# A change to a kernel

A Trainium2 kernel in raw Bass. Each change is traced through the code before it is run; then its result is given, and at the end why.

## The inputs

From the reference program:

~~~python
D_MODEL = 1024
BATCH = 1
SEQ = 512
DEPTH = 1
HGRN_KDIM = 128
HGRN_VDIM = 128
HGRN_HEADS = D_MODEL // HGRN_KDIM
HGRN_WIDTH = HGRN_HEADS * HGRN_KDIM
GLA_CHUNK = 64
SG_CHUNK = 128
SG_GROUP_CH = 128
SG_GROUPS = D_MODEL // SG_GROUP_CH
SG_WIDTH = SG_GROUPS * SG_GROUP_CH
IN_SPLITS = (HGRN_WIDTH, HGRN_WIDTH, HGRN_WIDTH, HGRN_WIDTH, HGRN_WIDTH,
             SG_WIDTH, SG_WIDTH, SG_WIDTH, D_MODEL, D_MODEL)
IN_WIDTH = 5 * HGRN_WIDTH + 3 * SG_WIDTH + 2 * D_MODEL
RMS_EPS = 1e-6
LN_EPS = 1e-5
LB_FLOOR = 1e-20
CHUNK = 64
MIX_WIDTH = D_MODEL
POOL_WIDTH = MIX_WIDTH // 2
POOL_WINDOWS = (2, 4, 8, 16)
POOL_GROUP = POOL_WIDTH // len(POOL_WINDOWS)
ATTN_HEADS = 8
HEAD_DIM = (MIX_WIDTH - POOL_WIDTH) // ATTN_HEADS
ATTN_WIDTH = ATTN_HEADS * HEAD_DIM
IDX_HEADS = 8
IDX_DIM = 64
TOPK_MAX = 256
Q_BLOCK = 128
ROPE_THETA = 10000.0
MEM_TOKENS = 256
MEM_HEADS = 4
MEM_HEAD_DIM = 128
MEM_WIDTH = MEM_HEADS * MEM_HEAD_DIM
N_GROUPS = 4
EXPERTS_PER_GROUP = 8
def setup_inputs(seed=0):
    out = dict(first_inputs(seed))
    for name, value in second_inputs(seed + 1).items():
        if name != "x":
            out[name + "_2"] = value
    return out
def setup_inputs(seed=0):
    import zlib
    import numpy as np
    out = dict(_drawn_inputs(seed))
    spreads = {}
    factors = {'ln_b': 3.783,
     'q_norm_2': 5.612,
     'k_norm_2': 4.76,
     'idx_k_norm_2': 3.475,
     'xattn_norm_2': 5.247,
     'mem_norm_2': 4.311,
     'xattn_q_norm_2': 5.267,
     'xattn_k_norm_2': 7.776,
     'router_group_b_2': 19.16,
     'router_expert_b_2': 35.247,
     'ffn_norm_2': 8.0}
    for name, (base, spread) in spreads.items():
        noise = np.random.default_rng([zlib.crc32(name.encode()), seed]).standard_normal(out[name].shape)
        drawn = base * np.exp(spread * noise) if base else spread * noise
        out[name] = __import__('jax').numpy.asarray(drawn.astype(out[name].dtype))
    for name, factor in factors.items():
        out[name] = (out[name] * factor).astype(out[name].dtype)
    return out
~~~

## The kernel

This version passes the check below. Parts that the changes do not touch are left out, as marked.

~~~python
import math
from contextlib import ExitStack
import numpy as np
import concourse.bass as bass
from concourse import mybir
ALU = mybir.AluOpType
ACT = mybir.ActivationFunctionType
AX_X = mybir.AxisListType.X
F32 = mybir.dt.float32
I32 = mybir.dt.int32
P = 128
T = 512
# ... lines 13 to 25 left out
MEM = 256
# ... lines 27 to 73 left out
    slot, before = UG_SLOT[unit]
# ... lines 75 to 96 left out
class Core:
# ... lines 98 to 112 left out
        runs = []
        for n in sorted(h.num for h in self.held):
            if runs and runs[-1][1] == n:
                runs[-1][1] = n + 1
            else:
                runs.append([n, n + 1])
        with self.nc.Block() as block:
            @block.gpsimd
            def _(pool):
                for a, b in runs:
                    pool.sem_clear(range(a, b))
        self.scope.close()
        self.scope, self.held = ExitStack(), []
    def slot(self, j):
        return self.W[:, j, :].rearrange("p (k c) -> p k c", c=P)
    def first_tiles(self, name, slots, kt=KT):
        def issue(sp, free):
            for i, j in enumerate(slots):
                free(j)
                sp.dma_start(self.W[:, j, 0:kt * P], self.dram[name][i]).then_inc(self.w_in[j], 16)
        return issue
    def first_group(self, name, n):
        def issue(sp, free):
            for j in range(n):
                free(j)
                sp.dma_start(self.W[:, j, :], self.dram[name][0:1, :, j, :].rearrange("h p c -> p (h c)"))\
                    .then_inc(self.w_in[j], 16)
        return issue
    def whole(self, name, base, n, c):
        def issue(sp, free):
            free(base + n - 1)
            sp.dma_start(self.wide(base, n, c), self.dram[name].rearrange("p (k c) -> p k c", c=c))\
                .then_inc(self.w_in[base], 16)
        return issue
    def place(self, i):
        def quarters(t):
            return t[:].rearrange("p k t -> p (k t)").rearrange("p (s c) -> p s c", c=KT * P)
        if i < 6:
            j = (0, 4, 8, 8, 0, 4)[i]
            return (self.W2 if i < 3 else self.W)[:, j:j + 4, :]
        return (self.W3[:], quarters(self.xT), quarters(self.hT), self.W4[:], quarters(self.x_rows))[i - 6]
    def as_gate_up(self, i):
        return self.place(i).rearrange("p s c -> p (s c)").rearrange("p (x k c) -> p x k c", x=2, c=2 * FF)
    def as_down(self, i):
        return self.place(i).rearrange("p s c -> p (s c)").rearrange("p (x f c) -> p x f c", x=2, c=D)
    def load_gate_up(self, sp, i, pair, h):
        src = self.dram["w_gu"][bass.ds(pair, 1), :, h, :].rearrange("x p c -> p (x c)").rearrange("p (s c) -> p s c", c=KT * P)
        sp.dma_start(self.place(i), src).then_inc(self.place_in[i], 16)
    def load_down(self, sp, i, pair):
        src = self.dram["w_dn"][bass.ds(pair, 1)].rearrange("x p c -> p (x c)").rearrange("p (s c) -> p s c", c=KT * P)
        sp.dma_start(self.place(i), src).then_inc(self.place_in[i], 16)
    def load_down_halves(self, sp, i, pair):
        src = self.dram["w_dn"][pair].rearrange("p (x f c) -> p x f c", x=2, c=D)
        for half, loaded in enumerate((self.last_half, self.place_in[i])):
            cols = slice(half * 512, half * 512 + 512)
            sp.dma_start(self.as_down(i)[:, :, :, cols], src[:, :, :, cols]).then_inc(loaded, 16)
    def load_part(self, sp, c):
        kind, u, h = PARTS[c]
        if kind == "g":
            self.load_gate_up(sp, c % PLACES, u, h)
        elif u == PAIRS - 1:
            self.load_down_halves(sp, c % PLACES, u)
        else:
            self.load_down(sp, c % PLACES, u)
    def first_parts(self, sp, free):
        for c in range(4):
            self.load_part(sp, c)
    def wide(self, j, n, c):
        return self.W[:, j:j + n, :].rearrange("p s c -> p (s c)").rearrange("p (k c) -> p k c", c=c)
def load_constants(core, ctx):
    nc = core.nc
    core.ones = ctx.enter_context(nc.sbuf_tensor("ones", [P, P], F32))
    core.ident = ctx.enter_context(nc.sbuf_tensor("ident", [P, P], F32))
    core.cols = ctx.enter_context(nc.sbuf_tensor("cols", [P, NCOLS], F32))
    core.eps = ctx.enter_context(nc.sbuf_tensor("eps", [P, 3], F32))
    core.spare = ctx.enter_context(nc.sbuf_tensor("spare", [P, 4], F32))
    core.xT = ctx.enter_context(nc.sbuf_tensor("xT", [P, KT, T], F32))
    core.hT = ctx.enter_context(nc.sbuf_tensor("hT", [P, KT, T], F32))
def col(core, name, k=0):
    c = COLS[name] + k
    return core.cols[:, c:c + 1]
def opening_stage(core, lead, rs, ahead):
    nc, dram, xT, hT = core.nc, core.dram, core.xT, core.hT
    PIECES = 4
    with ExitStack() as ctx:
        sq = ctx.enter_context(nc.sbuf_tensor("op_sq", [P, 2, T], F32))
        acc = ctx.enter_context(nc.sbuf_tensor("op_acc", [P, T], F32))
        pp = ctx.enter_context(nc.psum_tensor("op_p", [P, 2, 512], F32))
        total = ctx.enter_context(nc.psum_tensor("op_p_sum", [P, 512], F32))
        cols_in, ident_in, weighted, sq_done, acc_done, sum_done, rs_ready, lead_done, made = (core.sem("op_" + n) for n in (
            "cols", "ident", "weighted", "squares", "squares_added", "sum", "rs", "lead", "constants"))
        x_in = [core.sem("op_x") for _ in range(PIECES)]
        w0 = list(core.w_n)
        with nc.Block() as block:
            @block.sync
            def _(sp):
                sp.dma_start(core.cols[:], dram["cols"][:]).then_inc(cols_in, 16)
                for issue in ahead:
                    issue(sp, lambda j: None)
                sp.dma_start(core.ident[:], dram["ident"][:]).then_inc(ident_in, 16)
                sp.wait_ge(ident_in, 16)
            @block.tensor
            def _(pe):
                for n in range(2):
                    pe.wait_ge(core.w_in[n], w0[n] + 16)
                    for k in range(KT):
                        if n == 0:
                            pe.wait_ge(weighted, k + 1)
                        last = nc.tensor.matmul(pp[:, n, :], core.slot(n)[:, k, :], hT[:, k, :], start=(k == 0),
                                                stop=(k == KT - 1))
                        if (n, k) == (1, 3):
                            pe.wait_ge(made, 1)
                            pe.wait_ge(acc_done, KT)
                            nc.tensor.matmul(total[:], core.ones[:], acc[:], start=True, stop=True).then_inc(sum_done, 1)
                    last.then_inc(lead_done, 1)
            @block.scalar
            def _(act):
                n = KT // PIECES
                for i in range(PIECES):
                    act.dma_start(xT[:, n * i:n * i + n, :], dram["xT"][:, n * i:n * i + n, :]).then_inc(x_in[i], 16)
                nc.scalar.preload_act_table_set(LN_EXP)
                for k in range(KT):
                    act.wait_ge(x_in[k // n], 16)
                    if k >= 2:
                        act.wait_ge(acc_done, k - 1)
                    nc.scalar.activation(sq[:, k % 2], xT[:, k], ACT.Square).then_inc(sq_done, 1)
                act.wait_ge(sum_done, 1)
                nc.scalar.activation(rs, total[:], ACT.Ln, bias=core.eps[:, 0:1], scale=1.0 / D).then_inc(rs_ready, 1)
                act.wait_ge(rs_ready, 1)
                nc.scalar.activation(rs, rs, ACT.Exp, scale=-0.5).then_inc(rs_ready, 1)
            @block.vector
            def _(dve):
                nc.vector.memset(core.spare[:], 0.0)
# ... lines 246 to 286 left out
        S = sb("states", [P, 6, P])
# ... lines 288 to 730 left out
def blend_stage(core, yaT, vg, uT, gT, mT, xr, memT, rs1, rs, lead, scaled):
# ... lines 732 to 735 left out
    with ExitStack() as ctx:
# ... lines 737 to 752 left out
        pX, pY, pZ = (ctx.enter_context(nc.psum_tensor("bl_p_" + n, [P, 2, 512], F32)) for n in "xyz")
# ... lines 754 to 1263 left out
def residual_norm_stage(core, name, src, room, weight, scale, rs1, ahead, lead, rs):
# ... lines 1265 to 1273 left out
    with ExitStack() as ctx:
# ... lines 1275 to 1277 left out
        pX, pY, pZ = (ctx.enter_context(nc.psum_tensor("rn_p_" + n, [P, 2, 512], F32)) for n in "xyz")
# ... lines 1279 to 1506 left out
def mid_stage(core, bias, v2, y2, y2T, qkT, u, rs1, ahead=()):
# ... lines 1508 to 1511 left out
    with ExitStack() as ctx:
# ... lines 1513 to 1523 left out
        aux, proj_done, proj_out, sq_done, ss_done, rs_done, zn_done, dup_done, rot_done, rot_used, out_done = (
# ... lines 1525 to 1539 left out
        with nc.Block() as block:
# ... lines 1541 to 1551 left out
            def _(pe):
# ... lines 1553 to 1579 left out
                def rotate_head(j):
                    pe.wait_ge(zn_done, j + 2)
# ... lines 1582 to 1601 left out
                pe.wait_ge(zn_done, 1)
# ... lines 1603 to 1633 left out
            def _(act):
# ... lines 1635 to 1644 left out
                def inverse(i):
                    act.wait_ge(ss_done, i + 1)
                    if i >= 4:
                        act.wait_ge(zn_done, i - 3)
# ... lines 1649 to 1686 left out
            def _(dve):
                chain = Chain(dve, dch)
                def normed(i, z, weight, rows=P):
                    dve.wait_ge(rs_done, i + 1)
                    nc.vector.scalar_tensor_tensor(out=z, in0=z, scalar=col(core, weight)[0:rows], in1=rs[0:rows, i % 4],
                                                   op0=ALU.mult, op1=ALU.mult).then_inc(zn_done, 1)
# ... lines 1693 to 1706 left out
                def roped_head(j):
                    dve.wait_ge(zn_done, j + 2)
# ... lines 1709 to 1711 left out
                dve.wait_ge(aux, 16 * 7)
                normed(0, zk[0:64, :], "idx_norm", 64)
                roped_index(0)
                dve.wait_ge(dup_done, 1)
                roped(1, pss[:], kiT[:])
                roped_index(1)
                roped_index(2)
                roped_index(3)
                nc.vector.tensor_scalar(bias[:, 0, 0:P], hide[:], MASKED / HIDDEN, None, ALU.mult)
                dve.wait_ge(wi_out, 1)
                for u, (b, h) in enumerate(units):
                    w = (b + 1) * P
                    a = acc[b - 1][:, 0:w]
                    dve.wait_ge(relu, u + 1)
                    if h == 0:
                        nc.vector.tensor_scalar(a, rel[:, u % 3, 0:w], wi[:, b, h:h + 1], None,
                                                ALU.mult).then_inc(used, 1)
                    else:
                        nc.vector.scalar_tensor_tensor(out=a, in0=rel[:, u % 3, 0:w], scalar=wi[:, b, h:h + 1], in1=a,
                                                       op0=ALU.mult, op1=ALU.add).then_inc(used, 1)
                    dve.wait_ge(used, u + 1)
                for b in (1, 2, 3):
                    chain(nc.vector.tensor_tensor(acc[b - 1][:, b * P:(b + 1) * P], acc[b - 1][:, b * P:(b + 1) * P],
                                                  hide[:], ALU.add))
                for r in range(SEL // 8):
                    if r % 2 == 0:
                        normed_head(r // 2)
                        if r >= 4:
                            roped_head(r // 2 - 2)
                    for b in (1, 2, 3):
                        a = acc[b - 1][:, 0:(b + 1) * P]
                        chain(nc.vector.max(best[:, b - 1], a))
                        chain(nc.vector.match_replace(a, best[:, b - 1], a, REPLACED))
                for b in (1, 2, 3):
                    w = (b + 1) * P
                    nc.vector.tensor_scalar(bias[:, b, 0:w], acc[b - 1][:, 0:w], 0.5 * (REPLACED + HIDDEN), MASKED,
                                            ALU.is_gt, ALU.mult)
                roped_head(QK - 2)
                roped_head(QK - 1)
    for j, n in enumerate((32, 0, 16, 16, 32, 32, *[16] * 6)):
        core.w_n[j] += n
def cross_stage(core, q23, kT, v, oT, rs1, ahead=()):
    nc, hT = core.nc, core.hT
    H, MB = 4, MEM // P
    scale = float(P) ** -0.5
    with ExitStack() as ctx:
        def sb(n, shape):
            return ctx.enter_context(nc.sbuf_tensor("cr_" + n, shape, F32))
        def ps(n, shape):
            return ctx.enter_context(nc.psum_tensor("cr_p_" + n, shape, F32))
        sq, rs = (core.W4[:, n, :].rearrange("p (i t) -> p i t", t=T) for n in range(2))
        pr, prT = sb("probs", [P, 2, NB, MEM]), sb("probsT", [P, 2, MB, T])
        mx, nm, sm, rc = (sb(n, [P, H, NB]) for n in ("max", "negmax", "sum", "rec"))
        qT = [oT[:, 0], oT[:, 1], q23[:, 0], q23[:, 1]]
        pq, pss, pS, pT, pO = ps("q", [P, 2, 512]), ps("sum", [P, 512]), ps("S", [P, NB, MEM]), ps("T", [P, MB, 512]), ps("O", [P, 512])
        q_done, sq_done, ss_done, rs_done, zn_done, s_done, nm_done, p_done, n_done, t_done, t_out, o_done, y_out, dch, ach = (
            core.sem("cr_" + n) for n in ("q", "squares", "sums", "rs", "q_normed", "scores", "negmax", "probs", "normed",
                                          "turned", "turned_out", "o_done", "y_out", "dve_chain", "act_chain"))
        h_ready = core.sem("h_ready")
        w0 = list(core.w_n)
        score_at = [pS[:], flat(pq[:]).rearrange("p (b m) -> p b m", m=MEM)]
        with nc.Block() as block:
            @block.sync
# ... lines 1775 to 1780 stand in the diff
                    if half == 0:
                        pe.wait_ge(core.w_in[h], w0[h] + 16)
                    for k in range(4 * half, 4 * half + 4):
                        if h == 2 and k >= OUT2_SCALED:
                            pe.wait_ge(h_ready, k - OUT2_SCALED + 1)
                        last = nc.tensor.matmul(pq[:, h % 2, :], core.slot(h)[:, k, :], hT[:, k, :], start=(k == 0),
                                                stop=(k == KT - 1))
                    if half:
                        last.then_inc(q_done, 1)
                def sums(h):
                    pe.wait_ge(sq_done, h + 1)
                    if h:
                        pe.wait_ge(rs_done, h)
                    nc.tensor.matmul(pss[:], core.ones[:], sq[:, h % 2], start=True, stop=True).then_inc(ss_done, 1)
                def scores(h):
                    pe.wait_ge(zn_done, h + 1)
                    if h == 1:
                        pe.wait_ge(sq_done, 4)
                    if h >= 2:
                        pe.wait_ge(p_done, h - 1)
                    for b in range(NB):
                        last = nc.tensor.matmul(score_at[h % 2][:, b, :], qT[h][:, b * P:(b + 1) * P], kT[:, h, :], start=True, stop=True)
                    last.then_inc(s_done, 1)
                def turn(h):
                    pe.wait_ge(n_done, h + 1)
                    for c in range(MB):
                        if h:
                            pe.wait_ge(t_out, MB * (h - 1) + c + 1)
                        for b in range(NB):
                            last = nc.tensor.transpose(pT[:, c, b * P:(b + 1) * P], pr[:, h % 2, b, c * P:(c + 1) * P],
                                                       core.ident[:])
                        last.then_inc(t_done, 1)
                def values(h):
                    pe.wait_ge(t_out, MB * (h + 1))
                    if h:
                        pe.wait_ge(y_out, h)
                    for c in range(MB):
                        last = nc.tensor.matmul(pO[:], v[:, c, h * P:(h + 1) * P], prT[:, h % 2, c], start=(c == 0),
                                                stop=(c == MB - 1))
                    last.then_inc(o_done, 1)
                project(2, 0)
                sums(0)
                project(2, 1)
                scores(0)
                sums(1)
                project(3, 0)
                sums(2)
                project(3, 1)
                scores(1)
                turn(0)
                sums(3)
                scores(2)
                values(0)
                turn(1)
                scores(3)
                values(1)
                turn(2)
                values(2)
                turn(3)
                values(3)
            @block.scalar
            def _(act):
                chain = Chain(act, ach)
# ... lines 1844 to 1851 left out
                def inverse(h):
                    act.wait_ge(ss_done, h + 1)
                    if h >= 2:
                        act.wait_ge(zn_done, h - 1)
# ... lines 1856 to 1889 left out
            def _(dve):
                chain = Chain(dve, dch)
                def normed(h):
                    dve.wait_ge(rs_done, h + 1)
                    nc.vector.scalar_tensor_tensor(out=qT[h], in0=qT[h], scalar=col(core, "xq_norm"), in1=rs[:, h % 2],
                                                   op0=ALU.mult, op1=ALU.mult).then_inc(zn_done, 1)
# ... lines 1896 to 1928 left out
def sparse_attention_stage(core, qkT, v, bias, yT, first, u, y2, memT, kmT, vm, ahead=()):
# ... lines 1930 to 1934 left out
    with ExitStack() as ctx:
# ... lines 1936 to 1947 left out
        pT = ctx.enter_context(nc.psum_tensor("sa_T", [P, RINGT, 512], F32))
# ... lines 1949 to 1957 left out
        with nc.Block() as block:
# ... lines 1959 to 2090 left out
            def _(act):
# ... lines 2092 to 2108 left out
                def keys(i, bank):
                    act.wait_ge(k_done, i + 1)
                    nc.scalar.copy(flat(kmT[:, 2 * i:2 * i + 2]), pf[:, bank, :]).then_inc(k_out, 1)
                    act.wait_ge(k_out, i + 1)
                    nc.scalar.activation(sq[:, i], flat(kmT[:, 2 * i:2 * i + 2]), ACT.Square).then_inc(sq_done, 1)
# ... lines 2114 to 2117 left out
                def others(i):
# ... lines 2119 to 2127 left out
                    elif i == 10:
                        act.wait_ge(v_done, 1)
                        nc.scalar.copy(vm[:, 0], pf[:, 1, :]).then_inc(v_out, 1)
                        inverse(1, 0)
                    elif i == 12:
                        act.wait_ge(v_done, 2)
                        nc.scalar.copy(vm[:, 1], pf[:, 1, :]).then_inc(v_out, 1)
# ... lines 2135 to 2142 left out
            def _(dve):
# ... lines 2144 to 2184 left out
                def mem_normed(i):
                    dve.wait_ge(rs_done, i + 1)
                    k = flat(kmT[:, 2 * i:2 * i + 2])
# ... lines 2188 to 2231 left out
            return own.rearrange("p (a b c) -> p a b c", b=shape[1], c=shape[2])
        return own
    return take
class Lot:
    def __init__(self, core, ctx):
        nc = core.nc
        self.room = ctx.enter_context(nc.sbuf_tensor("moe_room", [P, KT * P + 6 * FF + 2 * D], F32))
        self.banks = ctx.enter_context(nc.psum_tensor("moe_banks", [P, 8, 512], F32))
        kept = ctx.enter_context(nc.sbuf_tensor("moe_kept", [P, 2 * NB + CAP + 8 * NB + NB + 2 * (P + 4) + 4 + 8], F32))
        take = carve(kept[:], 0)
        self.ids, self.iota, self.unit, self.slot = take(2 * NB), take(CAP), take(2 * NB), take(2 * NB)
        self.unit_off = take(2 * NB)
        self.rs, self.rs_gate, self.rs_slot, self.rs2, self.zeros = take(NB), take(2, NB), take(2, P + 4), take(2, 2), take(8)
        self.ixc = ctx.enter_context(nc.sbuf_tensor("ex_ix", [P, 7], I32))
        self.x_stored = core.sem("x_stored")
        self.y_out, self.y_free = [core.sem("y_stored"), core.sem("y_stored")], core.sem("y_free")
        self.most_ready = core.sem("most_ready")
        self.t_done, self.ta_out, self.tb_out, self.hid_done, self.hT_done, self.ya, self.yb = (
            core.sem(n) for n in ("rows_turned", "turned_a", "turned_b", "hidden", "hiddenT", "y_a", "y_b"))
    def preset(self, nc):
        for j, (s, n) in enumerate(((self.ta_out, 1), (self.tb_out, 1), (self.t_done, 2), (self.hid_done, 2), (self.hT_done, 1),
                                    (self.ya, 1), (self.yb, 1), (self.y_free, 2))):
            nc.vector.memset(self.zeros[:, j:j + 1], 0.0).then_inc(s, n)
def keep_on(core, bank, times):
    for _ in range(times):
        core.nc.tensor.matmul(bank, core.ones[:], core.ones[:], start=True, stop=True)
def routing_programs(core, lot, omT, x_rows, gate, most, ixg, hg, hg_in, out):
    nc, dram, xT = core.nc, core.dram, core.xT
    G = EXPERTS // EPG
    XK = 4
    SQUARES = 5
    take = carve(lot.room, KT * P)
    wr, br, desc, before = take(KT, 36), take(36), take(32), take(P)
    zT, logits = take(T)[0:36], take(NB, 36)
    gx, gk, go = take(NB, G), take(NB, G), take(NB, G)
    em, ek, A = take(NB, EXPERTS), take(NB, EXPERTS), take(NB, EXPERTS)
    Ac, O, OR = take(NB + 1, EXPERTS), take(2, NB, EXPERTS), take(2, NB, EXPERTS)
    m, at, rank, rnd = take(8, NB), take(2 * NB), take(2 * NB), take(2 * NB)
    at_slot, unit_one, unit_id = take(2 * NB, CAP), take(2 * NB, EXPERTS), take(2 * NB, EXPERTS)
    ss, s1 = take(NB, SQUARES), take(NB)
    ids, iota, unit, slot, rs, rs_gate, rs_slot = lot.ids, lot.iota, lot.unit, lot.slot, lot.rs, lot.rs_gate, lot.rs_slot
    sq = carve(lot.room, 0)(NB, 256)
    pp, pX, pz, pt, pR, pL = (lot.banks[:, 0:2], lot.banks[:, 2:4], lot.banks[:, 4], lot.banks[:, 5], lot.banks[:, 6],
                              lot.banks[:, 7])
    pC = pt[:, 256:256 + EXPERTS]
    ptl = pt[:, 0:NB * 36].rearrange("p (n c) -> p n c", c=36)
    pRn = pR[:, 0:NB * EXPERTS].rearrange("p (n e) -> p n e", e=EXPERTS)
    h_rows, out_rows = (t.rearrange("(n p) d -> p n d", p=P) for t in (core.h_rows, out))
    aux, wr_in, wr_ready, proj_done, added = (core.sem(n) for n in ("aux", "router_loaded", "router_scaled", "xo_done", "x_added"))
    turned, rows_out, sq_out, ss_ready, rs_ready = (core.sem(n) for n in (
        "x_turned", "x_rows_out", "squares", "squares_summed", "rs"))
    z_done, z_out, t_done, h_stored = (core.sem(n) for n in (
        "router_done", "router_copied", "logits_turned", "rows_stored"))
    expo, chosen, summed, ranked, spread, listed, spread_rs, listed_rs, ix_ready, hg_clear, dch = (core.sem(n) for n in (
        "exp", "chosen", "chosen_before", "ranked", "spread", "listed", "spread_rs", "listed_rs", "ix_ready", "rows_clear",
        "dve_chain"))
    w0 = list(core.w_n)
    def sync(sp):
        sp.dma_start(wr, dram["w_router"].rearrange("p (k c) -> p k c", c=36)).then_inc(wr_in, 16)
        for j in range(4, KT):
            sp.dma_start(core.W[:, j, 0:XK * P], dram["w_xo"][j]).then_inc(core.w_in[j], 16)
        sp.dma_start(br, dram["router_b"][0:1].partition_broadcast(P)).then_inc(aux, 16)
        sp.dma_start(desc, dram["moe_table"][:, 0:32]).then_inc(aux, 16)
# ... lines 2295 to 2302 stand in the diff
        core.load_part(sp, 5)
        core.load_part(sp, 6)
        sp.wait_ge(z_done, 1)
        core.load_part(sp, 7)
        sp.wait_ge(h_stored, 48)
        sp.wait_ge(lot.x_stored, 16)
        sp.wait_ge(sq_out, SQUARES)
        core.load_part(sp, 10)
    def tensor(pe):
        def project(i):
            pe.wait_ge(core.w_in[i], w0[i] + 16)
            if i >= 2:
                pe.wait_ge(added, i - 1)
            for k in range(XK):
                last = nc.tensor.matmul(pp[:, i % 2, :], core.slot(i)[:, k, :], omT[:, k, :], start=(k == 0),
                                        stop=(k == XK - 1))
            last.then_inc(proj_done, 1)
        def follow(i):
            pe.wait_ge(added, i + 1)
            if i >= 2:
                pe.wait_ge(rows_out, i - 1)
            for n in range(NB):
                last = nc.tensor.transpose(pX[:, i % 2, n * P:(n + 1) * P], xT[:, i, n * P:(n + 1) * P],
                                           core.ident[:])
            last.then_inc(turned, 1)
            if i == 0:
                pe.wait_ge(wr_ready, 1)
            last = nc.tensor.matmul(pz[0:36, :], wr[:, i, :], xT[:, i, :], start=(i == 0), stop=(i == KT - 1))
            if i == KT - 1:
                last.then_inc(z_done, 1)
        project(0)
        for i in range(1, KT):
            project(i)
            follow(i - 1)
        follow(KT - 1)
        pe.wait_ge(z_out, 1)
        for n in range(NB):
            last = nc.tensor.transpose(ptl[:, n, :], zT[:, n * P:(n + 1) * P], core.ident[0:36, 0:36])
        last.then_inc(t_done, 1)
        keep_on(core, pp[:, 0, 0:P], 31)
        pe.wait_ge(aux, 80)
        pe.wait_ge(chosen, 1)
        nc.tensor.matmul(pR[:, 0:P], before, flat(A), start=True, stop=False)
        pe.wait_ge(summed, 1)
        nc.tensor.matmul(pR[:, 0:P], core.ones[:], flat(Ac[:, 0:NB]), start=False, stop=True)
        nc.tensor.matmul(pC, core.ones[:], Ac[:, NB], start=True, stop=True).then_inc(ranked, 1)
        keep_on(core, pp[:, 0, 0:P], 11)
        pe.wait_ge(spread, 1)
        for j in range(2 * NB):
            for x in range(2):
                units = of_pairs(unit_id[:, j], x)
                last = nc.tensor.matmul(in_pairs(pL[CAP * x:CAP * x + CAP, 0:PAIRS]), at_slot[:, j], units, start=(j == 0),
                                        stop=(j == 2 * NB - 1))
        last.then_inc(listed, 1)
        keep_on(core, pp[:, 0, 0:P], 9)
        pe.wait_ge(spread_rs, 2)
        for kind, table in enumerate((unit_one, unit_id)):
            for j in range(2 * NB):
                for x in range(2):
# ... lines 2362 to 2368 stand in the diff
            if part and lo % 256 == 0:
                act.wait_ge(sq_out, part)
            own = lo % 256
            for n in range(NB):
                last = nc.scalar.activation(sq[:, n, own:own + hi - lo], x_rows[:, n, lo:hi], ACT.Square,
                                            accum_out=ss[:, n, part:part + 1])
            last.then_inc(sq_out, 1)
        def store(lo, hi):
            act.dma_start(h_rows[:, :, lo:hi], x_rows[:, :, lo:hi]).then_inc(h_stored, 16)
        for i in range(KT):
            act.wait_ge(turned, i + 1)
            nc.scalar.copy(x_rows[:, :, i * P:(i + 1) * P],
                           pX[:, i % 2, :].rearrange("p (n c) -> p n c", c=P)).then_inc(rows_out, 1)
            act.wait_ge(rows_out, i + 1)
            if i == 3:
                store(0, 512)
            if i == 5:
                store(512, 768)
            if i == KT - 1:
                store(768, D)
            if i % 2 and i < KT - 1:
                squares(i // 2, (i - 1) * P, (i + 1) * P)
            if i >= KT - 2:
                squares(i - 3, i * P, (i + 1) * P)
        act.wait_ge(ss_ready, 1)
        nc.scalar.activation(rs, s1, ACT.Ln, bias=core.eps[:, 0:1], scale=1.0 / D).then_inc(rs_ready, 1)
        act.wait_ge(rs_ready, 1)
        nc.scalar.activation(rs, rs, ACT.Exp, scale=-0.5).then_inc(rs_ready, 1)
        act.wait_ge(rs_ready, 2)
        act.wait_ge(expo, 1)
        nc.scalar.activation(gx, gx, ACT.Exp).then_inc(expo, 1)
        act.wait_ge(expo, 3)
        nc.scalar.activation(m[:, 5], m[:, 5], ACT.Exp).then_inc(expo, 1)
        nc.scalar.preload_act_table_set(SILU)
        act.dma_start(out_rows, x_rows[:]).then_inc(lot.x_stored, 16)
    def gpsimd(pool):
        pool.wait_ge(h_stored, 48)
        pool.wait_ge(hg_clear, 1)
        pool.wait_ge(ix_ready, 1)
        nc.gpsimd.indirect_dma_start(out=hg[:, 0, :], out_offset=None, in_=core.h_rows[:],
                                     in_offset=bass.IndirectOffsetOnAxis(ap=ixg[:, 0:1], axis=0),
                                     bounds_check=T - 1, oob_is_err=False).then_inc(hg_in[0], 16)
    def vector(dve):
        chain = Chain(dve, dch)
        def first_max(out, key, x, value, table, where, width):
            chain(nc.vector.tensor_reduce(value, x, AX_X, ALU.max))
            chain(nc.vector.tensor_tensor(key, x, value.unsqueeze(2).to_broadcast([P, NB, width]),
                                          ALU.is_equal))
            chain(nc.vector.tensor_tensor(key, key, table.unsqueeze(1).to_broadcast([P, NB, width]),
                                          ALU.mult))
            chain(nc.vector.tensor_reduce(where, key, AX_X, ALU.max))
            chain(nc.vector.tensor_tensor(out, key, where.unsqueeze(2).to_broadcast([P, NB, width]),
                                          ALU.is_equal))
        lot.preset(nc)
        nc.vector.memset(Ac[:, 0], 0.0)
        nc.vector.memset(rs_slot[:, :, P:], 0.0)
        nc.vector.memset(ixg[:, P:P + 3], T)
        chain(nc.vector.memset(hg[:], 0.0))
        dve.engine_nop().then_inc(hg_clear, 1)
        dve.wait_ge(wr_in, 16)
        ffn = core.cols[:, COLS["ffn"]:COLS["ffn"] + KT]
        nc.vector.tensor_tensor(wr, wr, ffn.unsqueeze(2).to_broadcast([P, KT, 36]),
                                ALU.mult).then_inc(wr_ready, 1)
# ... lines 2432 to 2483 left out
        chain(nc.vector.tensor_scalar(ixg[:, 0:PAIRS], pL[:, 0:PAIRS], 2.0 * T, None, ALU.add))
# ... lines 2485 to 2509 left out
def expert_programs(core, lot, most, ixg, hg, hg_in, out):
# ... lines 2511 to 2517 left out
    pG, pT, pH, pY, pL = lot.banks[:, 0:2], lot.banks[:, 2:4], lot.banks[:, 4], lot.banks[:, 5:7], lot.banks[:, 7]
    y_out, y_free = lot.y_out, lot.y_free
    ix_ready, gu_half, gu_done, silu_done, th_done, d_half, d_done, more_spread, more_listed, more_ready = (
        core.sem(n) for n in ("ix_ready", "gate_up_half", "gate_up", "silu", "hidden_turned", "down_half", "down", "spread_rounds",
                              "listed_rounds", "rounds_ready"))
# ... lines 2523 to 2529 left out
    def sync(sp):
        def first_round():
            for c in range(PLACES, len(PARTS)):
                kind, u, h = PARTS[c - PLACES]
                sp.wait_ge(d_done if kind == "d" else gu_done if h else gu_half, u + 1)
                core.load_part(sp, c)
# ... lines 2536 to 2661 left out
    def tensor(pe):
# ... lines 2663 to 2714 left out
        def first_round():
# ... lines 2716 to 2723 left out
            keep_on(core, pL[:, P:2 * P], 7)
            down_first(PAIRS - 2)
            down_first(PAIRS - 1)
        def list_rounds():
            pe.wait_ge(more_spread, 2)
            for n, what in enumerate((slot_id, slot_rs, at_slot)):
                for j in range(2 * NB):
                    for x in range(2):
                        units = of_pairs(at_unit[:, j], x)
                        last = nc.tensor.matmul(in_pairs(pL[CAP * x:CAP * x + CAP, n * (MORE // 2):(n + 1) * (MORE // 2)]), what[:, j],
# ... lines 2734 to 2799 left out
    def vector(dve):
# ... lines 2801 to 2846 left out
        def list_rounds():
# ... lines 2848 to 2865 left out
            chain(nc.vector.tensor_scalar(ixg[:, PAIRS:P], pL[:, 0:MORE // 2], 2.0 * T, None, ALU.add))
            nc.vector.tensor_scalar(ixg[:, PAIRS:P], ixg[:, PAIRS:P], 1, None, ALU.arith_shift_right).then_inc(more_ready, 1)
            chain(nc.vector.tensor_copy(lot.rs_slot[:, :, PAIRS:P],
                                        pL[:, MORE // 2:3 * (MORE // 2)].rearrange("p (k u) -> p k u", k=2)))
# ... lines 2870 to 2877 left out
def moe_stage(core, omT, x_rows, gate, most, ixg, hg, hg_in, out):
    nc = core.nc
    with ExitStack() as ctx:
        lot = Lot(core, ctx)
        route = routing_programs(core, lot, omT, x_rows, gate, most, ixg, hg, hg_in, out)
# ... lines 2883 to 2895 left out
                experts[2](pe)
            @block.scalar
            def _(act):
                route[3](act)
                experts[3](act)
            @block.vector
            def _(dve):
                route[4](dve)
                experts[4](dve)
def build(nc, dram, out):
    with ExitStack() as ctx:
        core = Core(nc, ctx, dram)
        load_constants(core, ctx)
        rs1 = ctx.enter_context(nc.sbuf_tensor("rs_final", [P, T], F32))
        core.W3 = ctx.enter_context(nc.sbuf_tensor("weight_slots_3", [P, 4, KT * P], F32))
        room3 = core.W3[:].rearrange("p s c -> p (s c)")
        yaT = room3.rearrange("p (k t) -> p k t", t=T)
        kmT = room3[:, 0:4 * MEM].rearrange("p (h m) -> p h m", m=MEM)
        vm = room3[:, 4 * MEM:4 * MEM + 2 * T].rearrange("p (m d) -> p m d", d=T)
        memT = room3[:, 4 * T:8 * T].rearrange("p (k m) -> p k m", m=MEM)
        omT = room3[:, 4 * T:8 * T].rearrange("p (h t) -> p h t", t=T)
        mixer = ExitStack()
        y2T = mixer.enter_context(nc.sbuf_tensor("y2T", [P, KT, T], F32))
        with ExitStack() as first:
            vg = y2T[:].rearrange("p k t -> p (k t)").rearrange("p (n d) -> p n d", d=D)
            gT = core.W[:, 0:4, :].rearrange("p s c -> p (s c)").rearrange("p (g t) -> p g t", t=T)
            def opening(sp, free):
                sp.dma_start(core.wide(5, 4, 512), dram["w_v"][0]).then_inc(core.w_in[5], 16)
                for n in range(3):
                    sp.dma_start(core.W[:, 9 + n, :], dram["w_u"][n]).then_inc(core.w_in[9 + n], 16)
            with nc.sbuf_tensor("gla_raw", [P, QKV, T], F32) as raw:
                opening_stage(core, [raw[:, n] for n in range(2)], rs1[:], [core.first_group("w_gla", 5), opening])
                gla_stage(core, yaT, vg, core.xT, gT, raw, rs1[:])
            core.recycle()
            mT = first.enter_context(nc.sbuf_tensor("mT", [P, KT, T], F32))
            xr = first.enter_context(nc.sbuf_tensor("x_again", [P, KT, T], F32))
            blend_stage(core, yaT, vg, core.xT, gT, mT, xr, memT, rs1[:], y2T[:, 2], [y2T[:, 3], y2T[:, 4]], SCALED)
        core.recycle()
        with ExitStack() as mix:
            def sb(name, shape):
                return mix.enter_context(nc.sbuf_tensor(name, shape, F32))
            work = sb("qkT_bias", [P, 8 + NB, T])
            qkT, bias = work[:, 0:8], work[:, 8:8 + NB]
            v2 = sb("v2", [P, NB, T])
            y2 = sb("y2", [P, NB, T])
            pool_u = sb("pool_u", [P, 4, 16 + T])
            mid_stage(core, bias, v2, y2, y2T, qkT, pool_u, y2T[:, 2], [
                core.first_tiles("w_pool_in", range(4, 8)), core.first_tiles("w_xk", range(8, 12))])
            core.recycle()
            sparse_attention_stage(core, qkT, v2, bias, y2T, 4, pool_u, y2, memT, kmT, vm, [
                core.first_tiles("w_out2", range(4))])
            core.recycle()
            residual_norm_stage(core, "w_out2", y2T, flat(work[:]), "xattn", "final", rs1[:],
                                [core.first_tiles("w_xq", range(4))], [omT[:, 0], omT[:, 1]], omT[:, 2])
        mixer.close()
        with ExitStack() as moe:
            def sb(name, shape, dt=F32):
                return moe.enter_context(nc.sbuf_tensor(name, shape, dt))
            core.h_rows = nc.dram_tensor("h_rows", [T, D], F32).ap()
            core.W2 = sb("weight_slots_2", [P, SLOTS, KT * P])
            core.W4 = sb("weight_slots_4", [P, 4, KT * P])
            x_rows, hg = sb("x_rows", [P, NB, D]), sb("ex_rows", [P, 2, D])
            core.x_rows = x_rows
            gate = sb("gate", [P, NB, 2])
            most, ixg = sb("most", [P, 1], I32), sb("ix_rows", [P, P + 3], I32)
            hg_in = [moe.enter_context(nc.semaphore(f"rows_in_{e}")) for e in range(2)]
            qmT = x_rows[:].rearrange("p n (a c) -> p (n a) c", c=T)[:, 0:2]
            cross_stage(core, qmT, kmT, vm, omT, omT[:, 2], [core.first_parts, core.first_tiles("w_xo", range(4), 4)])
            core.recycle()
            moe_stage(core, omT, x_rows, gate, most, ixg, hg, hg_in, out)
def _vec(a):
    return np.asarray(a).reshape(-1, P).T
def _tiles(w):
    k, c = w.shape
    return np.ascontiguousarray(w.reshape(k // P, P, c // P, P).transpose(2, 1, 0, 3)).reshape(c // P, P, k)
def _rows(w):
    return np.ascontiguousarray(w.reshape(w.shape[0] // P, P, w.shape[1]).transpose(1, 0, 2))
def layout(inputs):
    a = {k: np.asarray(v) for k, v in inputs.items()}
    arr = {"xT": _rows(np.ascontiguousarray(a["x"][0].T))}
    w = _tiles(a["w_in"][0])
    order = [[8 + h, 16 + h, h, 32 + h, 24 + h] for h in range(HEADS)]
    arr["w_gla"] = np.ascontiguousarray(w[np.array(order)].transpose(0, 2, 1, 3))
    arr["w_u"], arr["w_g"] = w[40:48], w[56:64]
    arr["w_v"] = np.stack([_rows(a["w_in"][0][:, 6 * D + 512 * h:6 * D + 512 * h + 512]) for h in range(2)])
    arr["w_s"] = np.ascontiguousarray(a["w_s"][0].transpose(2, 0, 1))
    arr["b_s"] = a["b_s"][0].reshape(1, -1)
    arr["ln_w"], arr["ln_b"] = a["ln_w"], a["ln_b"]
    wa, wb = _tiles(a["w_proj_a"][0]), _tiles(a["w_proj_b"][0])
    arr["w_merge"] = np.ascontiguousarray(np.stack([w[64:72], wa, w[72:80], wb], 1).transpose(0, 2, 1, 3))
    arr["w_out"] = _tiles(a["w_out"][0])
    w2 = a["w_in_2"][0]
    t2 = _tiles(w2[:, 0:2560])
    arr["w_pool_in"], arr["w_q"], arr["w_k"], arr["w_qi"] = t2[0:4], t2[4:8], t2[8:12], t2[16:20]
    arr["w_ki"] = _tiles(np.concatenate([w2[:, 2560:2632], np.zeros((D, P - 72), w2.dtype)], 1))
    arr["w_v2"] = _rows(w2[:, 1536:2048]).reshape(P, -1)
    arr["pool_w"] = np.ascontiguousarray(a["pool_w_2"][0].transpose(1, 0, 2))
    arr["w_out2"] = _tiles(a["w_out_2"][0])
    arr["memT"] = _rows(np.ascontiguousarray(a["mem_2"][0].T))
    arr["w_xq"] = _tiles(a["xattn_wq_2"][0])
    arr["w_xk"] = _tiles(a["xattn_wkv_2"][0][:, 0:512])
    arr["w_xv"] = _rows(a["xattn_wkv_2"][0][:, 512:1024]).reshape(P, -1)
    arr["w_router"] = _rows(np.concatenate([a["router_group_w_2"][0], a["router_expert_w_2"][0]], 1)).reshape(P, -1)
    arr["router_b"] = np.concatenate([a["router_group_b_2"], a["router_expert_b_2"]], 1)
    gw, uw, dw = (a[f"expert_w_{n}_2"][0] for n in ("gate", "up", "down"))
    gu = np.concatenate([gw.reshape(EXPERTS, KT, P, FF), uw.reshape(EXPERTS, KT, P, FF)], 3)
    arr["w_gu"] = np.ascontiguousarray(gu.reshape(2, 2, EPG, 2, KT // 2, P, 2 * FF).transpose(2, 0, 5, 3, 1, 4, 6)).reshape(
        PAIRS, P, 2, -1)
    arr["w_dn"] = np.ascontiguousarray(dw.reshape(2, 2, EPG, FF // P, P, D).transpose(2, 0, 4, 1, 3, 5)).reshape(PAIRS, P, -1)
    arr["w_xo"] = _tiles(a["xattn_wo_2"][0])
    parts = {
        "norm_w": _vec(a["norm_w"]), "lb": np.concatenate([_vec(a["lower_bounds"][0, 0]), _vec(a["lower_bounds"][0, 1])], 1),
        "gnorm": _vec(a["gnorm_w"]), "final": _vec(a["final_norm_w"]), "mix": _vec(a["mix_norm_2"]),
        "pool_scale": _vec(a["pool_scale_2"]), "q_norm": np.tile(a["q_norm_2"].reshape(-1, 1), (2, 1)),
        "k_norm": np.tile(a["k_norm_2"].reshape(-1, 1), (2, 1)),
        "idx_norm": np.tile(a["idx_k_norm_2"].reshape(-1, 1), (2, 1)), "xattn": _vec(a["xattn_norm_2"]),
        "mem": _vec(a["mem_norm_2"]), "xq_norm": _vec(a["xattn_q_norm_2"]), "xk_norm": _vec(a["xattn_k_norm_2"]),
        "ffn": _vec(a["ffn_norm_2"]),
    }
    arr["cols"] = np.ascontiguousarray(np.concatenate([parts[n] for n in COLS_N], 1))
    return arr
def shape_constants():
    s = np.arange(P)
    keep = np.ones((P, T), np.float32)
    keep[:, ::P] = 0.0
    masks = np.zeros((P, LEVELS + 1, P), np.int32)
    for l in range(LEVELS):
        half = P >> (l + 1)
        masks[:, l] = ((s[:, None] // (2 * half)) == (s[None] // (2 * half))) & ((s[:, None] // half) != (s[None] // half))
    masks[:, LEVELS] = np.eye(P)
    half = 32
    inv = (10000.0 ** (-np.arange(0, 2 * half, 2, dtype=np.float32) / np.float32(2 * half))).astype(np.float32)
    ang = np.arange(T, dtype=np.float32)[:, None] * np.tile(inv, 4)[None, :]
    rot = np.zeros((P, P), np.float32)
    for m in range(P):
# ... lines 3031 to 3062 left out
~~~

## The check

Each version is built for the chip and then run in the instruction-level simulator with its race detector on. The run must end, and the outputs must be finite and agree with the reference within bounds. A version can fail by a data race, a semaphore race, a deadlock, NaN or inf, wrong values, a read of memory that it has not written, or a refusal by the build. The simulator fills memory that was never written with NaN and refuses most reads of bytes that still belong to an earlier tile.

## Change 1, to the kernel above

~~~diff
--- before.py
+++ after.py
@@ -1775,6 +1775,8 @@
             def _(sp):
                 for issue in ahead:
                     issue(sp, lambda j: sp.wait_ge(q_done, j - 1) if j >= 2 else None)
+                sp.wait_ge(zn_done, 4)
+                core.load_part(sp, 9)
             @block.tensor
             def _(pe):
                 def project(h, half):
@@ -2295,8 +2297,7 @@
         sp.dma_start(ids, dram["moe_table"][:, 64:64 + 2 * NB]).then_inc(aux, 16)
         sp.dma_start(before, dram["before"][:]).then_inc(aux, 16)
         sp.dma_start(iota, dram["moe_iota"][:, 0:CAP]).then_inc(aux, 16)
-        for c in (8, 9):
-            core.load_part(sp, c)
+        core.load_part(sp, 8)
         sp.wait_ge(proj_done, 4)
         core.load_part(sp, 4)
         sp.wait_ge(proj_done, KT)
@@ -2362,7 +2363,7 @@
                     last = nc.tensor.matmul(in_pairs(pz[CAP * x:CAP * x + CAP, kind * PAIRS:(kind + 1) * PAIRS]), at_slot[:, j],
                                             of_pairs(table[:, j], x), start=(j == 0), stop=(j == 2 * NB - 1))
         last.then_inc(listed_rs, 1)
-        keep_on(core, pL[:, P:2 * P], 12)
+        keep_on(core, pL[:, P:2 * P], 4)
     def scalar(act):
         nc.scalar.preload_act_table_set(LN_EXP)
         def squares(part, lo, hi):
~~~

### Trace

1. The diff by hunk.
 - `cross_stage`, sync block: adds `sp.wait_ge(zn_done, 4)` and `core.load_part(sp, 9)` after the `ahead` loop. It touches `zn_done`, place 9 and `place_in[9]`.
 - `routing_programs`, `sync`: the loop over 8 and 9 becomes `core.load_part(sp, 8)`. Only part 9 leaves.
 - `routing_programs`, `tensor`: the last `keep_on` on `pL[:, P:2 * P]` runs 4 times, not 12. It touches bank 7, columns 128 to 255.

2. Which bytes does part 9 fill? `place` has six entries from `if i < 6` and five in the tuple, so 11 places. The tuple at `[9 - 6]` is `self.W4[:]`: 4 slots of 1024 fp32. With PLACES 11, `c % PLACES` is 9. Part 10 is loaded separately into `x_rows`, and `first_round` starts at `range(PLACES, ...)`, which fits. The definition of PARTS is left out, but the same call with the same argument built the same transfer before. `core.W4` is created by `sb("weight_slots_4", ...)` before `cross_stage` is called, so the name exists and the space is owned.

3. Who else uses W4 inside the cross stage? `sq, rs = (core.W4[:, n, :]... for n in range(2))`: slot 0 is `sq` with two 512-column halves, and slot 1 is `rs` with two. The DMA overwrites both. Other working tensors are separate: `pr`, `prT`, `mx` and the rest come from `sb`, `qT` lies in `oT` and `q23`, `oT` is in W3, and the `rs1` argument is `omT[:, 2]`.

4. Does `zn_done >= 4` cover the last use of `rs`? `normed(h)` waits `rs_done` at h+1, reads `rs[:, h % 2]` and increments `zn_done` once.
 - h=0: rs half 0, value 1.
 - h=2: half 0 again; `inverse(2)` waits `zn_done` 1 before reusing it.
 - h=3: half 1, value 4.
 Four heads give exactly 4, and `scores(3)` itself needs `zn_done` 4. Value 4 means all four reads have completed. ScalarE's write for head 3 precedes `rs_done` 4, which `normed(3)` waits for. Closed for `rs`.

5. Does it cover `sq`, which TensorE reads? `sums(3)` waits `sq_done` 4, reads `sq[:, 1]` and increments `ss_done` to 4. `inverse(3)` begins with `act.wait_ge(ss_done, h + 1)`, so ScalarE follows that matmul; then `rs_done` 4, then `zn_done` 4. Matmuls start and complete in program order by the Trainium skill's TensorE page, so `sums(0..2)` are done as well. The squares that wrote `sq` precede `sq_done` 4. The chain is write, matmul, inverse, normed, DMA, with a semaphore at each step. The bodies at lines 1844 to 1851 and 1856 to 1889 are left out, but the printed waits carry the chain.

6. Can SP hang there? Before the new wait SP issues parts 0 to 3, then `w_xo` tiles with `free(2)` waiting `q_done` 1 and `free(3)` waiting `q_done` 2. `project(2)` and `project(3)` need `w_in[2]` and `w_in[3]`, loaded by the previous stage's `first_tiles("w_xq", range(4))`. Nothing leading to `zn_done` 4 waits on a transfer that SP issues after its new wait. No cycle.

7. Does the transfer survive the stage's end? It may be in flight when `core.recycle()` clears the held semaphores. `first_parts` already increments `place_in[0..3]` in this stage for use after that recycle, so the `place_in` list must outlive it; entry 9 belongs to the same list. `zn_done` is cleared only after the block in which SP waits on it. `place_in[9]` still receives one 16 for this part, since the old load is gone, so the expert waits keep their values.

8. Does routing write W4 before the experts read it? Its buffers are carved from `lot.room`, or are `x_rows`, `xT`, `W`, `hg`. The old code loaded place 9 early in routing with no wait, and the printed lines of routing name no access to W4. Part 8 still goes to `hT`, whose cross-stage readers finished before the block ended.

9. Does the shorter `keep_on` lose anything? Its matmuls carry no increment, each is `start=True, stop=True`, and no wait counts them. The list in `pL[:, 0:PAIRS]` is other columns of that bank; `list_rounds` writes its columns before reading them. Is a bank conflict with VectorE's read of `pL` newly possible? The first filler stands in the same place, behind `spread_rs` 2, and fewer of them only shorten the window. The lines that increment `spread_rs` are left out, but their relation to that filler is unchanged. The later TensorE work has its own waits, mostly unprinted; a filler orders no other engine.

10. Forecast: the riskiest access is the DMA into W4 over `sq` and `rs`; `sp.wait_ge(zn_done, 4)` closes it, through `inverse`'s wait on `ss_done`. No fault was found, and a pass is expected. The remaining doubt is in unprinted lines.

Verdict before the run: it passes the check (chance of passing: 93 in 100).

### Result

The version passed the check. It also gave the right result on a Trainium2 chip.

## Why change 1 passed

A near version failed with a data race:

~~~text
RaceCondition: Single-core race (core 0)
WRITE(weight_slots_4) without proper synchronization with prior op READ(weight_slots_4) which is DVE instruction #1678, but this WRITE is only synchronized with DVE instructions through #1669. The current op is SDMA packets on HWDGE queue of SP (qSPDynamicHW) engines 0,1,2,3,4,5,6,7,8,9,10,11,12,13,14,15 (#160 on engine 0).
[cut]
~~~

From that version to this one:

~~~diff
--- before.py
+++ after.py
@@ -178,6 +178,4 @@
         for c in range(4):
             self.load_part(sp, c)
-    def ninth_part(self, sp, free):
-        self.load_part(sp, 9)
     def wide(self, j, n, c):
         return self.W[:, j:j + n, :].rearrange("p s c -> p (s c)").rearrange("p (k c) -> p k c", c=c)
@@ -1778,4 +1776,6 @@
                 for issue in ahead:
                     issue(sp, lambda j: sp.wait_ge(q_done, j - 1) if j >= 2 else None)
+                sp.wait_ge(zn_done, 4)
+                core.load_part(sp, 9)
             @block.tensor
             def _(pe):
@@ -2962,5 +2962,5 @@
             hg_in = [moe.enter_context(nc.semaphore(f"rows_in_{e}")) for e in range(2)]
             qmT = x_rows[:].rearrange("p n (a c) -> p (n a) c", c=T)[:, 0:2]
-            cross_stage(core, qmT, kmT, vm, omT, omT[:, 2], [core.first_parts, core.first_tiles("w_xo", range(4), 4), core.ninth_part])
+            cross_stage(core, qmT, kmT, vm, omT, omT[:, 2], [core.first_parts, core.first_tiles("w_xo", range(4), 4)])
             core.recycle()
             moe_stage(core, omT, x_rows, gate, most, ixg, hg, hg_in, out)
~~~

Part 9 lands in `core.W4`, and its slots 0 and 1 are `sq` and `rs` throughout `cross_stage`. The early transfer could break by overwriting `rs[:, h % 2]` before VectorE's `normed(h)` has read it.

The near version issued `core.ninth_part` last in `ahead`. SP's strongest wait by then was `q_done` 2, from the fourth `w_xo` tile. TensorE reaches that increment after `scores(0)`, which waits only for `zn_done` 1, so the printed waits order no later `normed` before the transfer. The message fits: a WRITE to `weight_slots_4` against a DVE READ, #1678, with synchronization only through #1669. #1678 is likely one of `normed(1)` to `normed(3)`; the message does not say which.

Here `sp.wait_ge(zn_done, 4)` precedes `core.load_part(sp, 9)`. Each `normed` increments `zn_done` once, so 4 covers every `rs` read. It also covers `sq`: `sums(3)` raises `ss_done` to 4, `inverse(3)` waits for it, and `normed(3)` waits for `rs_done` 4. Matmuls complete in program order, by the Trainium skill's TensorE page, so the earlier `sums` are covered too.

The rule comes from the message and the code: a DMA write must be ordered after the last read of its bytes. In the kernel before the change, part 9 was issued in `routing_programs`, after the cross stage's block. The chip run was right as well.

The trace in hindsight. The forecast was right. Steps 3, 4 and 5 decided it: step 3 found `sq` and `rs` under the transfer, step 4 counted four `zn_done` increments, and step 5 carried the wait back to TensorE's reads of `sq`. No step's conclusion is false here, but step 8's list of routing's buffers is incomplete: `ids`, `iota`, `rs` and others are carved from `kept`, and `gate` and `ixg` are tensors of their own; none of these lies in `core.W4`. Step 5 rested partly on the omitted body of `inverse`, step 7 on the unprinted creation of `place_in`, step 8 on unprinted routing lines, and step 9 on the unprinted increments of `spread_rs`. The pass settles those doubts for the simulator's check, including the shorter `keep_on`; the chip's right result shows no visible harm there.

To carry over. When a weight load is moved up into a stage that uses the same slots as scratch, find the last reader on every engine and check that the issuing queue's wait reaches it; a wait on an earlier product such as `q_done` may cover only the first head.
